# A change to a kernel

A Trainium2 kernel in Tile. Each change is traced through the code before it is run; then its result is given, and at the end why.

## The inputs

From the reference program:

~~~python
D_MODEL = 1024
BATCH = 1
SEQ = 1024
DEPTH = 1
DEC_BATCH = 8
DEC_SEQ = 16
PAST_LEN = 128
CHUNK = 64
MIX_WIDTH = D_MODEL
HEAD_DIM = 64
RWKV_WIDTH = MIX_WIDTH // 2
RWKV_HEADS = RWKV_WIDTH // HEAD_DIM
ATT_WIDTH = MIX_WIDTH - RWKV_WIDTH
ATT_HEADS = ATT_WIDTH // HEAD_DIM
DECAY_LORA = 64
ICLR_LORA = 64
GATE_LORA = 128
RWKV_COLS = 3 * RWKV_WIDTH + DECAY_LORA + ICLR_LORA + GATE_LORA
RWKV_SPLITS = [RWKV_WIDTH, 2 * RWKV_WIDTH, 3 * RWKV_WIDTH,
               3 * RWKV_WIDTH + DECAY_LORA, 3 * RWKV_WIDTH + DECAY_LORA + ICLR_LORA]
ATT_COLS = 3 * ATT_WIDTH
IN_COLS = RWKV_COLS + ATT_COLS
LEFT_CHUNKS = 8
ATT_WINDOW = LEFT_CHUNKS * CHUNK
BAND = ATT_WINDOW + CHUNK
REL_MAX = 128
N_REL = 2 * REL_MAX + 1
D_FF = 2816
NORM_EPS = 1e-5
GN_EPS = 64e-5
NEG_INF = -1e30
kernel_name = "rwkv7_chunkband_hymba_macaron_step"
_first_inputs = setup_inputs
_narrow_inputs = setup_inputs
~~~

The reference program's inputs, by name, type and shape:

~~~text
x_prompt: float32 [1, 1024, 1024]
x_sample: float32 [8, 16, 1024]
state_shift: float32 [1, 8, 1792]
state_wkv: float32 [1, 8, 8, 64, 64]
cache_attn_k: float32 [1, 8, 8, 128, 64]
cache_attn_v: float32 [1, 8, 8, 128, 64]
norm_ff1: float32 [1, 1024]
w_ff1_gate: float32 [1, 1024, 2816]
w_ff1_up: float32 [1, 1024, 2816]
w_ff1_down: float32 [1, 2816, 1024]
norm_mix: float32 [1, 1024]
w_in: float32 [1, 1024, 3328]
mu_shift: float32 [1, 1792]
w0: float32 [1, 512]
w_lora_up: float32 [1, 64, 512]
a0: float32 [1, 512]
a_lora_up: float32 [1, 64, 512]
g_lora_up: float32 [1, 128, 512]
k_k: float32 [1, 512]
k_a: float32 [1, 512]
r_k: float32 [1, 8, 64]
ln_x_w: float32 [1, 512]
ln_x_b: float32 [1, 512]
rel_bias: float32 [1, 8, 257]
w_out: float32 [1, 1024, 1024]
norm_ff2: float32 [1, 1024]
w_ff2_gate: float32 [1, 1024, 2816]
w_ff2_up: float32 [1, 1024, 2816]
w_ff2_down: float32 [1, 2816, 1024]
norm_final: float32 [1024]
~~~

## The kernel

This version passes the check below. Parts that the changes do not touch are left out, as marked.

~~~python
import math
from contextlib import ExitStack
import concourse.bass as bass
import concourse.tile as tile
from concourse import mybir
from concourse.masks import make_identity
from concourse._compat import with_exitstack
F32 = mybir.dt.float32
F32R = mybir.dt.float32r
AF = mybir.ActivationFunctionType
ALU = mybir.AluOpType
AX = mybir.AxisListType
PSUM = bass.MemoryType.PSUM
P = 128
DM = 1024
KC = DM // P
NPT = 8
NT = 9
T = NT * P
TG = 384
DFF = 2816
NF = DFF // P
NB, NQ = 8, 16
HD = 64
NPAIR = 4
NH = 2 * NPAIR
NRC = 14
L = 32
NG = 5
NCK = 8 * NG
SPAN = 1 + 1024 + NB * (NQ + 1)
DECAY = math.exp(-0.5)
NEG = -1e30
# ... lines 34 to 37 left out
def _flat(t):
    return t.rearrange("p c l -> p (c l)")
PARTS = ((0, 320), (640, 256))
HEAD_ORDER = (0, 2, 4, 6, 1, 3, 5, 7)
HEADS = (slice(0, HD), slice(HD, P))
QK = [(p, kind) for p in range(NPAIR) for kind in range(2)]
NQK = 8
def _bank(k, name):
    return k.psum.tile([P, 512], F32, tag=k.ptag, bufs=k.pbufs, name=name)
def _constants(k, a):
    nc = k.nc
    c = k.const
    def t(shape, name):
        return c.tile(shape, F32, tag=name, name=name)
    k.ident = t([P, P], "ident")
    make_identity(nc, k.ident)
    k.mhalf = t([P, 8], "mhalf")
    nc.gpsimd.memset(k.mhalf, -0.5)
    k.vec = t([P, V_N], "vec")
def _vectors(k, parts, queue):
    nc = k.nc
    r, n = parts[0][0], sum(x[1] for x in parts)
    rows = k.h.tile([n, P], F32, tag="vrows", bufs=1, name="vrows")
    for r0, m, ap in parts:
        queue.dma_start(rows[r0 - r:r0 - r + m, :], ap.rearrange("(c p) -> c p", p=P))
    ps = _bank(k, "ps_v")
    nc.tensor.transpose(ps[:, :n], rows, k.ident[:n, :n])
    nc.vector.tensor_copy(k.vec[:, r:r + n], ps[:, :n])
def _more_vectors(k, a):
    nc = k.nc
    def t(shape, name):
        return k.const.tile(shape, F32, tag=name, name=name)
# ... lines 70 to 80 left out
def _bias_tables(k, a):
# ... lines 82 to 84 left out
    room = k.xgp.tile([P, KC * TG], F32, tag="xg", bufs=6, name="room")
# ... lines 86 to 98 left out
    for p in range(NPAIR):
        yield
        buf = k.xgp.tile([P, KC * TG], F32, tag="xg", bufs=6, name="bias")
# ... lines 102 to 121 left out
def _split(k, dst, raw):
    k.nc.scalar.activation(dst[:, 0], raw, AF.Copy)
    k.nc.gpsimd.tensor_tensor(dst[:, 1], raw, dst[:, 0].bitcast(F32), ALU.subtract)
def _load_w(k, src, shape, rearr, **kw):
    raw = k.w.tile([P] + shape, F32, tag="raw", bufs=k.nraw, name="raw")
    k.wq.dma_start(raw, src.rearrange(rearr, **kw) if rearr else src)
    pool, nspl = k.spl
    d = pool.tile([P, 2] + shape, F32R, tag="spl", bufs=nspl, name="spl")
    _split(k, d, raw)
    return d
def _cols(k, w, f0):
    return _load_w(k, w[:, f0:f0 + P], [KC, P], "(c p) f -> p c f", p=P)
def _rms(k, x, junk):
    nc = k.nc
    ss = k.sm.tile([P, 1], F32, tag="ss", name="ss")
    rs = k.sm.tile([P, 1], F32, tag="rs", name="rs")
    nc.scalar.activation(junk, x, AF.Square, accum_out=ss)
    nc.vector.tensor_scalar(rs, ss, 1.0 / DM, 1e-5, ALU.mult, ALU.add)
    nc.gpsimd.tensor_tensor(ss, rs, k.mhalf[:, 0:1], ALU.pow)
    return ss
def _xg_tile(k):
    return k.xgp.tile([P, KC, TG], F32R, tag="xg", bufs=6, name="xg")
# ... lines 144 to 164 left out
def _mm_cols(k, ps, w, g):
    while len(k.xg) <= g:
        next(k.norm)
    hi, lo = k.xg[g]
    mm = k.nc.tensor.matmul
    for c in range(KC):
        mm(ps, w[:, 0, c], hi[:, c], start=c == 0, stop=False)
        mm(ps, w[:, 0, c], lo[:, c], start=False, stop=False)
        mm(ps, w[:, 1, c], hi[:, c], start=False, stop=c == KC - 1)
def _x_forms(k, part, xns):
    nc = k.nc
    o, n = PARTS[part]
    FX, FT = k.F[part]
    def turned(c, half):
        ps = k.turn(part, c)
        t = o + half * n
        end = t + n
        while t < end:
            i, r = divmod(t, P)
            m = min(P - r, end - t)
            at = t - o - half * n
            nc.tensor.transpose(ps[:, at:at + m], xns[i - o // P][r:r + m, c * P:c * P + P],
                                k.ident[r:r + m, r:r + m])
            t += m
        return ps[:, :n]
    for c in range(4):
        buf = k.bsp.tile([P, k.bsw], F32, tag=k.bst, bufs=k.nbs, name="bs")
# ... lines 192 to 207 left out
def _form_tile(pool, part, forms):
    return pool.tile([P, 2, forms, 4, PARTS[part][1]], F32R, tag=f"F{forms}", bufs=1, name="F")
def _w_forms(k, src):
    nc = k.nc
    raw = k.w.tile([P, KC, 2 * P], F32, tag="raw", bufs=2, name="raw")
# ... lines 213 to 215 left out
    def form(x):
        d = k.w.tile([P, 2, 4, P], F32R, tag="frm", bufs=7, name="frm")
        nc.scalar.activation(d[:, 0], x, AF.Copy)
        nc.gpsimd.tensor_tensor(d[:, 1], x, d[:, 0].bitcast(F32), ALU.subtract)
        return d
    def comb(x, y, op):
        d = k.w.tile([P, 4, P], F32, tag="cmb", bufs=3, name="cmb")
        nc.vector.tensor_tensor(d, x, y, op)
        return d
# ... lines 225 to 233 left out
def _gate_up(k, wg, wu, hd, m, between=None):
    nc = k.nc
    hs = [k.hx.tile([P, 2, 2, n], F32, tag=f"hs{p}", bufs=1, name="hs") for p, (o, n) in enumerate(PARTS)]
    for up, w in enumerate((wg, wu)):
# ... lines 238 to 246 left out
        for t, p in turns:
# ... lines 248 to 255 left out
            if new:
                tag = "a" if bank == "a" else "bc"
                st[bank] = k.psum.tile([P, 512], F32, tag=f"{tag}{p}", bufs=2, name="pa" if bank == "a" else "pb")[:, :n]
# ... lines 259 to 266 left out
            def keep(name):
                r = k.w.tile([P, 320], F32, tag="r", bufs=4, name="r")[:, :n]
                nc.scalar.activation(r, ps, AF.Copy, scale=scale)
                st[name] = r
            def whole(r, f, half):
                h = hs[p][:, f, half]
                y = k.hx.tile([P, k.ny], F32, tag="y", bufs=k.nyb, name="y")[:, :n]
                nc.vector.scalar_tensor_tensor(y, ps, scale, st[r], ALU.mult, ALU.add)
                if up:
                    nc.gpsimd.tensor_tensor(h, h, y, ALU.mult)
                else:
                    nc.scalar.activation(h, y, AF.Silu)
# ... lines 279 to 298 left out
def _gain(k, src, pool, tag):
    gain = pool.tile([P, DM], F32, tag=tag, bufs=1, name="gain")
    k.nc.scalar.dma_start(gain, src[None, :].to_broadcast([P, DM]))
    return gain
def _gate_up_banks(k, s, pool):
    k.psum = pool(s, "psum_a", space=PSUM)
    def turn(part, c):
        tag = ("a", "bc")[c // 4] + str(1 if part else c % 2)
        return k.psum.tile([P, 512], F32, tag=tag, bufs=2, name="ps_n")
    k.turn = turn
def _down_w(k, wd, f):
    raw = k.w.tile([P, DM], F32, tag="raw", bufs=k.nraw, name="raw")
    k.nc.sync.dma_start(raw, wd[f * P:(f + 1) * P, :])
    pool, n = k.dspl[f % len(k.dspl)]
    d = pool.tile([P, 2, DM], F32R, tag="spl", bufs=n, name="spl")
    _split(k, d, raw)
    return d
def _down(k, s, pool, wd, hd, xd, done, beside=(), then=None):
    nc = k.nc
    mm = nc.tensor.matmul
# ... lines 319 to 325 left out
    k.psum, k.ptag, k.pbufs = pool(s, "psum_b", space=PSUM), "g", 8
    def x_load(i):
        k.x.append(k.xp.tile([P, DM], F32, tag=f"x{i}", bufs=1, name="x"))
        nc.sync.dma_start(k.x[i], xd[i])
    k.x = []
    for m in range(NF // 2):
        raw = hp[0].tile([P, 2, T], F32, tag="hr", bufs=1, name="hr")
        nc.sync.dma_start(raw, hd[m])
        h = hp[m % 2].tile([P, 2, 2, T], F32R, tag="h", bufs=1, name="h")
# ... lines 335 to 360 left out
def _shift_mix(k, out, cur, prev, c):
    nc = k.nc
    nc.scalar.activation(out, prev, AF.Copy, scale=k.vec[:, V_MU + c:V_MU + c + 1])
    nc.vector.scalar_tensor_tensor(out, cur, k.omu[:, c:c + 1], out, ALU.mult, ALU.add)
def _sample_view(t):
    return t[:, 1025:SPAN].rearrange("p (b l) -> p b l", l=NQ + 1)
def _project(k, a):
    nc = k.nc
    mm = nc.tensor.matmul
    w = a["w_in"][0]
    io, pr = k.io, k.pr
    k.kso = io.tile([P, NH, HD], F32, tag="kso", bufs=1, name="kso")
    st = pr.tile([NB * NRC, P], F32, tag="st", bufs=1, name="st")
    nc.scalar.dma_start(st, a["state_shift"][0].rearrange("b (c p) -> (b c) p", p=P))
    ps = k.psum.tile([P, 512], F32, tag="g", name="ps_st")
    nc.tensor.transpose(ps[:, :NB * NRC], st, k.ident[:NB * NRC, :NB * NRC])
    stt = pr.tile([P, NB, NRC], F32, tag="stt", bufs=1, name="stt")
    nc.vector.tensor_copy(stt.rearrange("p b c -> p (b c)"), ps[:, :NB * NRC])
    last = pr.tile([P, NB + 1, NRC], F32, tag="last", bufs=1, name="last")
    def shifted(c):
        wt = k.first.pop(0) if k.first else _cols(k, w, c * P)
        pt = pr.tile([P, SPAN], F32, tag="pt", bufs=4, name="pt")
# ... lines 383 to 385 left out
        for g in range(3):
            ps = k.psum.tile([P, 512], F32, tag="g", name="ps_p")
# ... lines 388 to 397 left out
    def low(c, **kw):
        pt = shifted(c)
        sv = _sample_view(pt)
        m = pr.tile([P, T], F32, name="low", **kw)
        _shift_mix(k, m[:, :1024], pt[:, 1:1025], pt[:, 0:1024], c)
        ms = m[:, 1024:].rearrange("p (b l) -> p b l", l=NQ)
        _shift_mix(k, ms, sv[:, :, 1:], sv[:, :, :NQ], c)
        return m
# ... lines 406 to 423 left out
    ps = k.psum.tile([P, 512], F32, tag="g", name="ps_l")
    nl = (NB + 1) * NRC
    nc.tensor.transpose(ps[:nl, :P], last.rearrange("p b c -> p (b c)"), k.ident)
    lt = pr.tile([nl, P], F32, tag="st", bufs=1, name="lt")
# ... lines 428 to 430 left out
def _attention_inputs(k, a):
    nc = k.nc
    mm = nc.tensor.matmul
    io = k.io
    w = a["w_in"][0]
    for p, kind in QK[NQK:]:
        _attention_in(k, w, p, kind)
    _caches_out(k, "ck_s", k.kso)
    k.vd = k.tc.dram_tile([NT, P, 512], F32, name="vd")
    v0 = (NRC + 8) * P
    for half in range(2):
        cols = slice(v0 + 256 * half, v0 + 256 * half + 256)
        wv = [_load_w(k, w[4 * P * j:4 * P * (j + 1), cols], [4, 256], "(c p) f -> p c f", p=P) for j in range(2)]
        for i in range(NT):
            hi, lo = k.xg[i // 3]
            s = slice((i % 3) * P, (i % 3) * P + P)
            ps = k.psum.tile([P, 512], F32, tag="g", name="ps_av")
            for c in range(KC):
                wc = wv[c // 4]
                mm(ps[:, :256], hi[:, c, s], wc[:, 0, c % 4], start=c == 0, stop=False)
                mm(ps[:, :256], hi[:, c, s], wc[:, 1, c % 4], start=False, stop=False)
                mm(ps[:, :256], lo[:, c, s], wc[:, 0, c % 4], start=False, stop=c == KC - 1)
            t = io.tile([P, 4, HD], F32, tag="ev", bufs=4, name="vt")
            nc.scalar.activation(_flat(t), ps[:, :256], AF.Copy)
            hs = slice(4 * half, 4 * half + 4)
            k.aq.dma_start(k.vd[i, :, 256 * half:256 * half + 256], _flat(t))
            if 4 <= i < NPT:
                k.aq.dma_start(
                    k.o["cv_p"][0, 0, hs, (i - 4) * P:(i - 3) * P, :].rearrange("h t d -> t h d"), t)
            elif i == NPT:
                _caches_out(k, "cv_s", t, hs)
def _caches_out(k, name, t, heads=slice(0, NH)):
    for b in range(NB):
        k.aq.dma_start(k.o[name][0, b, heads].rearrange("h t d -> t h d"), t[b * NQ:(b + 1) * NQ])
def _attention_in(k, w, p, kind):
# ... lines 466 to 468 left out
    def tile(dt, name):
        return k.io.tile([P, TG], dt, tag="ev", bufs=4, name=name)
    d = k.tc.dram_tile([2, 2, HD, T], F32, name=f"qk{kind}{p}")
    (k.kd if kind else k.qd)[p] = d
    for g in range(3):
        s = slice(g * TG, g * TG + TG)
        ps = k.psum.tile([P, 512], F32, tag="g", name="ps_qk")
# ... lines 476 to 489 left out
        tiles = (4, 5) if g == 1 else (6, 7, 8)
        tp = k.psum.tile([P, 512], F32, tag="g", name="ps_ko")
# ... lines 492 to 501 left out
def _prepare_constants(k, a):
    nc = k.nc
    def t(shape, name):
        return k.pr.tile(shape, F32, tag=name, bufs=1, name=name)
    k.gmask = t([P, 2 * L], "gmask")
    nc.gpsimd.memset(k.gmask, 1.0)
    for q in range(4):
        s = slice(32 * q, 32 * q + 32)
        for half, op in ((slice(0, L), ALU.is_gt), (slice(L, 2 * L), ALU.is_ge)):
            nc.gpsimd.affine_select(
                out=k.gmask[s, half], in_=k.gmask[s, half], pattern=[[1, L]], compare_op=op,
                fill=0.0, base=0, channel_multiplier=-1)
    k.bones2 = t([P, 2], "bones2")
    nc.gpsimd.memset(k.bones2, 0.0)
    nc.gpsimd.memset(k.bones2[0:64, 0:1], 1.0)
    nc.gpsimd.memset(k.bones2[64:128, 1:2], 1.0)
    k.bones = t([P, P], "bones")
    nc.gpsimd.memset(k.bones, 0.0)
    for h in HEADS:
        nc.gpsimd.memset(k.bones[h, h], 1.0)
    k.scanm = {}
    for l in (L, NQ):
        m = t([P, 8, l], f"scan{l}")
        nc.gpsimd.memset(m, 1.0)
        nc.gpsimd.memset(m[:, :, 0:1], 0.0)
        k.scanm[l] = m
    k.lora = [t([P, 512], "lora_w"), t([P, 512], "lora_a")]
    for j, name in enumerate(("w_lora_up", "a_lora_up")):
        nc.gpsimd.memset(k.lora[j], 0.0)
        nc.sync.dma_start(k.lora[j][HEADS[j]], a[name][0])
    k.gw = t([P, 512], "lora_g")
    nc.sync.dma_start(k.gw, a["g_lora_up"][0])
def _rwkv_prepare(k, p, low, pr, pk, pv):
    for g in range(NG):
        q = _prepare_tokens(k, p, g, low, pr, pk, pv)
        _prepare_more(k)
        k.begun.append(q)
def _prepare_more(k):
    if k.scaled:
        _prepare_products(k, k.scaled.pop(0))
    if k.begun:
        _prepare_chunks(k, k.begun[0])
        k.scaled.append(k.begun.pop(0))
def _prep_bank(k, name):
    return k.psr.tile([P, 512], F32, tag="r", bufs=3, name=name)
def _prepare_tokens(k, p, g, low, pr, pk, pv):
    nc = k.nc
    mm = nc.tensor.matmul
# ... lines 550 to 552 left out
    cs = slice(p * P, p * P + P)
# ... lines 554 to 557 left out
    def tmp(name, l=ln):
        return k.pr.tile([P, 8, l], F32, tag="t", bufs=k.nt, name=name)
# ... lines 560 to 594 left out
    q.rn = k.pr.tile([P, 4], F32, tag="rn", bufs=2, name="rn")
# ... lines 596 to 598 left out
def _prepare_chunks(k, q):
    nc = k.nc
    mm = nc.tensor.matmul
    p, g = q.p, q.g
    cs = slice(p * P, p * P + P)
# ... lines 604 to 606 left out
    def col(r0):
        return k.vec[:, r0 + p:r0 + p + 1]
    def unit(name):
        return k.pr.tile([P, 8, 2 * L], F32, tag="u", bufs=k.nu, name=name)
    rnb = k.pr.tile([P, 4, HD], F32, tag="t", bufs=k.nt, name="rnb")
# ... lines 612 to 629 left out
def _prepare_products(k, q):
    nc = k.nc
    mm = nc.tensor.matmul
    p, g, ar, kb = q.p, q.g, q.ar, q.kb
    cs = slice(p * P, p * P + P)
# ... lines 635 to 637 left out
    def col(r0):
        return k.vec[:, r0 + p:r0 + p + 1]
    def unit(name):
        return k.pr.tile([P, 8, 2 * L], F32, tag="u", bufs=k.nu, name=name)
# ... lines 642 to 662 left out
    vt = k.pr.tile([P, 2, P], F32, tag="vtok", bufs=2, name="vtok")
# ... lines 664 to 669 left out
    mm(pb, k.bones, r, start=True, stop=True)
    gb = k.pr.tile([P, 2, 8 * L], F32, tag="u", bufs=k.nu, name="gb")
# ... lines 672 to 677 left out
def _invert(k, *parts):
    nc = k.nc
    am = k.iv.tile([P, L, L], F32, tag="inv_a", bufs=k.niv, name="inv_a")
    w = k.iv.tile([P, L, L], F32, tag="inv_w", bufs=k.niv, name="inv_w")
    n, rows = 0, []
    for p, g0, g1 in parts:
        rows.append(slice(n, n + 16 * (g1 - g0)))
        n += 16 * (g1 - g0)
        nc.sync.dma_start(am[rows[-1]], k.ad[p][g0:g1].rearrange("g h c s t -> (g h c) s t"))
    nc.gpsimd.memset(w, 0.0)
    nc.gpsimd.memset(_flat(w)[:, 0:L * L:L + 1], 1.0)
    for s in range(L - 1):
        r, m = s + 1, L - 1 - s
        u = k.iv.tile([P, r, m], F32, tag="inv_t", bufs=2, name="inv_t")
        nc.vector.tensor_tensor(u[:n], w[:n, 0:r, s:s + 1].to_broadcast([n, r, m]),
                                am[:n, s:s + 1, s + 1:].to_broadcast([n, r, m]), ALU.mult)
        nc.vector.tensor_tensor(w[:n, 0:r, s + 1:], w[:n, 0:r, s + 1:], u[:n], ALU.add)
    for (p, g0, g1), r in zip(parts, rows):
        nc.sync.dma_start(k.inv[p][:, g0:g1].rearrange("s g x t -> (g x) s t"), w[r])
def _chunk_constants(k, a):
    nc = k.nc
    def t(shape, name):
        return k.rw.tile(shape, F32, tag=name, bufs=1, name=name)
    k.wst = [t([P, NPAIR, 2, 2, P], f"wst{i}") for i in range(2)]
    for w in k.wst:
        nc.vector.tensor_copy(w[0:HD].rearrange("r p e i (h d) -> r (p e i h) d", d=HD),
                              k.ident[0:HD, None, 0:HD].to_broadcast([HD, 4 * NH, HD]))
def _rwkv_load(k, i):
    nc = k.nc
    rw = k.rw
    g, j = divmod(i, 2)
    cj = slice(4 * j, 4 * j + 4)
    q = _K()
    if j == 0:
        k.tt = rw.tile([P, 2, 8, L], F32, tag="tt", bufs=2, name="tt")
        nc.sync.dma_start(k.tt.rearrange("s a c t -> s (a c t)"), k.inv[:, :, g].rearrange("b s x t -> (b s) (x t)"))
    q.tt = k.tt[:, :, cj]
    q.mov = rw.tile([P, 4, NH, HD], F32, tag="mov", bufs=2, name="mov")
    nc.sync.dma_start(q.mov[HD:HD + L].rearrange("r c h d -> r c (h d)"),
                      k.vmd[g][:, j].rearrange("(c r) x -> r c x", r=L))
    q.wout = rw.tile([P, NH, 4, 2 * L], F32, tag="wout", bufs=2, name="wout")
    nc.sync.dma_start(q.wout[0:HD], k.ard[g].rearrange("(h d) c l -> d h c l", d=HD)[:, :, cj])
    nc.sync.dma_start(q.wout[HD:P].rearrange("r h c l -> r h (c l)"), k.grd[g][:, :, cj].rearrange("h r c l -> r h (c l)"))
    q.wst = k.wst[i % 2]
    for e in range(2):
        nc.sync.dma_start(q.wst[HD:P, :, e].rearrange("r p i x -> r p (i x)"),
                          k.wsd[g][:, HEADS[e], 2 * j:2 * j + 2].rearrange("p r i x -> r p (i x)"))
    n = 4 * (L if g < 4 else NQ)
    t0 = 256 * g + j * n
    q.gb = rw.tile([P, NPAIR, 2, n], F32, tag="gb", bufs=2, name="gb")
    nc.sync.dma_start(q.gb.rearrange("p b g t -> p (b g) t"), k.gb[:, :, :, t0:t0 + n].rearrange("p b g t -> p (b g) t"))
    return q
def _post_bank(k, name):
    return k.psc.tile([P, 512], F32, tag="p", bufs=1, name=name)
def _sample_states(k, a, j, mov):
    nc = k.nc
    for p in range(NPAIR):
        sin = k.rw.tile([P, 4, HD], F32, tag="sin", bufs=4, name="sin")
        nc.sync.dma_start(sin, a["state_wkv"][0, 4 * j:4 * j + 4, 2 * p:2 * p + 2].rearrange("b h v k -> (h v) b k"))
        ps = _post_bank(k, "ps_si")
        for b in range(4):
            nc.tensor.transpose(ps[0:HD, b * P:(b + 1) * P], sin[:, b], k.ident)
        nc.scalar.copy(mov[0:HD, :, 2 * p:2 * p + 2].rearrange("r b h d -> r b (h d)"),
                       ps[0:HD].rearrange("p (b x) -> p b x", x=P))
def _rwkv_run(k, a, i, pq, q, nq):
    nc = k.nc
    mm = nc.tensor.matmul
    rw = k.rw
    q.y = rw.tile([P, 4, 2, HD], F32, tag="y", bufs=2, name="y")
    post = iter(()) if pq is None else _rwkv_post(k, i - 1, pq)
    fin = None
    if i == 7:
        fin = rw.tile([HD, 1, NH, HD], F32, tag="y", bufs=2, name="fin")
    for c in range(4):
        cc = 4 * i + c
        mov, wout = q.mov[:, c], q.wout[:, :, c]
        wst = q.wst[:, :, c % 2, c // 2].rearrange("r p (h d) -> r p h d", d=HD)
        pw, pu = (k.cbank[:, 128 * j:128 * j + 128].rearrange("p (a d) -> p a d", a=2)
                  for j in (cc % 2, 1 - cc % 2))
        px = k.cbank[:, 256:].rearrange("p (a d) -> p a d", a=NPAIR)
        for hh in HEAD_ORDER:
            s = slice(L * (hh // 2), L * (hh // 2) + L)
            mm(pw[s, hh % 2], wout[0:HD + L, hh, 0:L], mov[0:HD + L, hh], start=True, stop=True)
        wx = rw.tile([P, 2, HD], F32, tag="wx", bufs=2, name="wx")
        nc.vector.tensor_copy(wx, pw)
        for hh in HEAD_ORDER:
            s = slice(L * (hh // 2), L * (hh // 2) + L)
            mm(pu[s, hh % 2], q.tt[s, hh % 2, c], wx[s, hh % 2], start=True, stop=True)
        for j in range(4):
            copy = nc.scalar.copy if j % 2 else nc.vector.tensor_copy
            copy(mov[HD + L:P, 2 * j:2 * j + 2], pu[L * j:L * j + L])
        for hh in range(NH):
            mm(px[HEADS[hh % 2], hh // 2], wst[:, hh // 2, hh % 2], mov[:, hh], start=True, stop=True)
        py = _post_bank(k, "ps_yc")[:, :P].rearrange("p (a d) -> p a d", a=2)
        for hh in HEAD_ORDER:
            s = slice(L * (hh // 2), L * (hh // 2) + L)
            mm(py[s, hh % 2], wout[:, hh, L:], mov[:, hh], start=True, stop=True)
        if i == 7 and c == 3:
            nxt = fin[:, 0]
        elif i >= 8:
            nxt = mov[0:HD]
        else:
            nxt = q.mov[0:HD, c + 1] if c < 3 else nq.mov[0:HD, 0]
        for h in range(2):
            s = HEADS[h]
            nc.vector.tensor_tensor(nxt[:, h:NH:2], px[s],
                                    k.pc[s, :, cc:cc + 1].to_broadcast([HD, NPAIR, HD]), ALU.mult)
        nc.scalar.copy(q.y[:, c], py)
        next(post, None)
        if c == 1 and 7 <= i < 2 * NG - 1:
            _sample_states(k, a, i - 7, nq.mov)
    if i == 2 * NG - 1:
        for _ in _rwkv_post(k, i, q):
            pass
    if i == 7:
        _state_out(k, fin, lambda p: k.o["wkv_p"][0, 0:1, 2 * p:2 * p + 2])
    elif i >= 8:
        b0 = 4 * (i - 8)
        _state_out(k, q.mov, lambda p: k.o["wkv_s"][0, b0:b0 + 4, 2 * p:2 * p + 2])
def _state_out(k, st, dst):
    nc = k.nc
    n = st.shape[1]
    for p in range(NPAIR):
        ps = _post_bank(k, "ps_so")
        for b in range(n):
            nc.tensor.transpose(ps[:, b * HD:(b + 1) * HD], st[0:HD, b, 2 * p:2 * p + 2].rearrange("r h d -> r (h d)"),
                                k.ident[0:HD, 0:HD])
        so = k.rw.tile([P, 4, HD], F32, tag="so", bufs=2, name="so")
        nc.scalar.activation(_flat(so[:, :n]), ps[:, :n * HD], AF.Copy)
        nc.sync.dma_start(dst(p).rearrange("b h v k -> (h v) b k"), so[:, :n])
def _rwkv_post(k, i, q):
    nc = k.nc
    rw = k.rw
    ln = L if i < 8 else NQ
    y = q.y.rearrange("p c a d -> p (c a) d")
    m = rw.tile([P, NH], F32, tag="gn_m", bufs=2, name="gn_m")
    nc.vector.tensor_reduce(m, y, AX.X, ALU.add)
    nc.vector.tensor_scalar(m, m, 1.0 / HD, None, ALU.mult)
    nc.gpsimd.tensor_tensor(y, y, m[:, :, None].to_broadcast([P, NH, HD]), ALU.subtract)
    sq = rw.tile([P, NH, HD], F32, tag="gn_sq", bufs=1, name="gn_sq")
    nc.scalar.activation(sq, y, AF.Square)
    yield
    s = rw.tile([P, NH], F32, tag="gn_s", bufs=2, name="gn_s")
    nc.vector.tensor_reduce(s, sq, AX.X, ALU.add)
    nc.vector.tensor_scalar(s, s, 1.0 / HD, 64e-5, ALU.mult, ALU.add)
    nc.gpsimd.tensor_tensor(s, s, k.mhalf, ALU.pow)
    nc.gpsimd.tensor_tensor(y, y, s[:, :, None].to_broadcast([P, NH, HD]), ALU.mult)
    yield
    yield
    y = q.y.rearrange("p c a d -> p c (a d)")
    ps = _post_bank(k, "ps_y")
    for c in range(4):
        nc.tensor.transpose(ps[:, c * P:(c + 1) * P], y[:, c], k.ident)
    o = rw.tile([P, NPAIR, 4 * ln], F32, tag="yo", bufs=1, name="yo")
    src = ps.rearrange("p (c b l) -> p b c l", c=4, l=L)[:, :, :, :ln]
    for b in range(NPAIR):
        nc.vector.tensor_tensor(o[:, b].rearrange("p (c l) -> p c l", l=ln), src[:, b],
                                q.gb[:, b, 0].rearrange("p (c l) -> p c l", l=ln), ALU.mult)
    nc.gpsimd.tensor_tensor(o, o, q.gb[:, :, 1], ALU.add)
    t0 = 128 * i if i < 8 else 1024 + 64 * (i - 8)
    t, c0 = divmod(t0, TG)
    nc.sync.dma_start(k.mixd[t][:, 0:NPAIR, c0:c0 + 4 * ln], o)
    yield
def _rwkv(k, a):
    _chunk_constants(k, a)
    k.cbank = k.psc.tile([P, 512], F32, tag="c", bufs=1, name="ps_c")
    n = 2 * NG
    pq, q = None, _rwkv_load(k, 0)
    k.nc.vector.memset(q.mov[0:HD, 0], 0.0)
    for i in range(n):
        nq = _rwkv_load(k, i + 1) if i + 1 < n else None
        _rwkv_run(k, a, i, pq, q, nq)
        pq, q = q, nq
        yield
def _attention_load(k, p):
    at = k.at
    dq = k.aq
    q = _K()
    q.ks = [at.tile([P, T], F32R, tag="kt", bufs=4, name="kt") for h in range(2)]
    q.v = at.tile([P, NT, P], F32, tag="v", bufs=2, name="v")
    q.bias = at.tile([P, 4, 256], F32, tag="bias", bufs=k.nbias, name="bias")
    q.qs = []
    for c in range(3):
        s = slice(TG * c, TG * c + TG)
        q.qs.append(at.tile([P, 2, 2, TG], F32R, tag="q", bufs=3, name="q"))
        for half in HEADS:
            dq.dma_start(q.qs[c][half].rearrange("d j h t -> d (j h) t").bitcast(F32),
                           k.qd[p][:, :, :, s].rearrange("j h d t -> d (j h) t"))
        if c == 0 or p == 0:
            cols = s if p == 0 else slice(0, T)
            for h in range(2):
                for j in range(2):
                    dq.dma_start(q.ks[h][HEADS[j], cols].bitcast(F32), k.kd[p][j, h, :, cols])
            i = slice(3 * c, 3 * c + 3) if p == 0 else slice(0, NT)
            dq.dma_start(q.v[:, i], k.vd[i, :, p * P:p * P + P].rearrange("i t d -> t i d"))
        if c == 0:
            dq.dma_start(q.bias, k.bias[p])
    return q
def _sample_load(k, p, a, q):
    at = k.at
    qn = at.tile([P, 4, 2, NQ], F32, tag="qs", bufs=1, name="qs")
    k.aq.dma_start(qn.rearrange("p b e l -> p (b e l)"), k.qs[p])
    q.qz = at.tile([P, 4, 2, 2, NQ], F32, tag="z", bufs=1, name="qz")
# ... lines 881 to 883 left out
    q.ck = at.tile([P, NB, 2, HD], F32, tag="ck", bufs=1, name="ck")
    q.cv = at.tile([P, NB, 2, HD], F32, tag="cv", bufs=1, name="cv")
# ... lines 886 to 888 left out
    q.kc = at.tile([P, NB, P], F32, tag="kc", bufs=1, name="kc")
def _sample_keys(k, q, b):
    ps = k.psum.tile([P, 512], F32, tag="a", bufs=2, name="ps_kc")
    for j in range(4):
        k.nc.tensor.transpose(ps[:, j * P:j * P + P], q.ck[:, b + j].rearrange("p h d -> p (h d)"), k.ident)
    k.nc.vector.tensor_copy(_flat(q.kc[:, b:b + 4]), ps)
def _attention_scores(k, q, i, h):
    nc = k.nc
    mm = nc.tensor.matmul
    at = k.at
# ... lines 899 to 901 left out
    def scores(ps, c0, n):
        for j in range(2):
            mm(ps, q.qs[i // 3][:, j, h, t:t + P], q.ks[h][:, c0:c0 + n], start=j == 0, stop=j == 1)
    ps = k.psum.tile([P, 1024], F32, tag="s", bufs=2, name="ps_s")
# ... lines 906 to 923 left out
    nm = at.tile([P, 1], F32, tag="nm", bufs=4, name="nm")
    nc.vector.tensor_reduce(nm, ps[:, :n], AX.X, ALU.max, negate=True)
    u.e = at.tile([P, 5 * P], F32, tag="e", bufs=2, name="e")
    sm = at.tile([P, 1], F32, tag="sum", bufs=4, name="sum")
# ... lines 928 to 931 left out
def _attention_turn(k, u):
    nc = k.nc
    u.pt = k.at.tile([P, 5 * P], F32, tag="ptr", bufs=4, name="ptr")
    for c0 in range(0, u.n, 512):
        c1 = min(u.n, c0 + 512)
        pp = k.psum.tile([P, 512], F32, tag="a", bufs=2, name="ps_pt")
        for j in range(c0, c1, P):
            nc.tensor.transpose(pp[:, j - c0:j - c0 + P], u.e[:, j:j + P], k.ident)
        nc.scalar.copy(u.pt[:, c0:c1], pp[:, :c1 - c0])
def _attention_out(k, p, us):
    nc = k.nc
    mm = nc.tensor.matmul
    po = k.psum.tile([P, 512], F32, tag="a", bufs=2, name="ps_o")
# ... lines 945 to 960 left out
    if j == 0:
        k.am = k.at.tile([P, 3, P], F32, tag="am", bufs=2, name="am")
# ... lines 963 to 965 left out
def _attention(k, a):
    units = [(p, i, h) for p in range(NPAIR) for i in range(NT) for h in range(2)]
    done = []
    q = nq = None
    for n in range(len(units) + 2):
        if n < len(units):
            p, i, h = units[n]
            if (i, h) == (0, 0):
                q = nq or _attention_load(k, p)
                nq = None
                _sample_load(k, p, a, q)
            elif (i, h) == (4, 0) and p + 1 < NPAIR:
                nq = _attention_load(k, p + 1)
            done.append(_attention_scores(k, q, i, h))
            if h == 1 and i in (5, 6):
                _sample_keys(k, q, 4 * (i - 5))
        if 0 <= n - 1 < len(units):
            _attention_turn(k, done[n - 1])
        if n >= 2 and units[n - 2][2] == 1:
            _attention_out(k, units[n - 2][0], done[n - 3:n - 1])
        yield
def _out_weights(k, w, cs):
    return [_load_w(k, w[c * P:(c + 1) * P, :], [DM], None) for c in cs]
def _mix_load(k, x, xd, i):
    g, j = divmod(i, 3)
    mix = k.w.tile([P, KC, P], F32, tag="raw", bufs=k.nraw, name="mix")
    k.nc.sync.dma_start(mix, k.mixd[g][:, :, j * P:j * P + P])
    k.nc.sync.dma_start(x, xd[i])
    return mix
def _mix_split(k, mix):
    nc = k.nc
    s = k.mxp.tile([P, 2, KC, P], F32R, tag="mx", bufs=2, name="mx")
    nc.scalar.activation(s[:, 0], mix, AF.Copy)
    nc.vector.tensor_tensor(s[:, 1], mix, s[:, 0].bitcast(F32), ALU.subtract)
    return s
def _out_proj(k, ws, s, x, steps=((0, KC),)):
    nc = k.nc
    mm = nc.tensor.matmul
    bank = [k.psum.tile([P, 512], F32, tag="g", name="ps_wo") for n in range(2)]
# ... lines 1005 to 1017 left out
def tile_encoder_step(ctx: ExitStack, tc: tile.TileContext, *aps):
# ... lines 1019 to 1026 left out
    def pool(stack, name, side="left", **kw):
        kw.setdefault("bufs", 1)
        return stack.enter_context(tc.tile_pool(name=name, side=side, reuse_waits="tile", **kw))
    def x_rows(i):
        return a["x_prompt"][0, i * P:(i + 1) * P, :] if i < NPT else a["x_sample"].rearrange("b t d -> (b t) d")
    k.const = ctx.enter_context(tc.tile_pool(name="const", bufs=1))
    k.sm = ctx.enter_context(tc.tile_pool(name="sm", bufs=4))
    xd = [tc.dram_tile([P, DM], F32, name=f"xd{i}") for i in range(NT)]
    k.pc = k.const.tile([P, NPAIR, NCK], F32, name="pc")
# ... lines 1036 to 1040 left out
    k.inv = tc.dram_tile([NPAIR, L, NG, 16, L], F32, name="inv")
    k.gb = tc.dram_tile([P, NPAIR, 2, T], F32, name="gb")
    k.mixd = [tc.dram_tile([P, KC, TG], F32, name=f"mix{g}") for g in range(3)]
    with ExitStack() as s_rw, ExitStack() as s_xg:
        hd = [tc.dram_tile([P, 2, T], F32, name=f"hd{m}") for m in range(NF // 2)]
        w = [a[f"w_ff1_{name}"][0] for name in ("gate", "up", "down")]
        with ExitStack() as sr, ExitStack() as s:
# ... lines 1048 to 1058 left out
            def norm_part(p):
                xns = []
                for i in (range(5), range(5, 9))[p]:
                    x = k.w.tile([P, DM], F32, tag="frm", bufs=7, name="xn")
                    nc.sync.dma_start(x, x_rows(i))
                    junk = k.hx.tile([P, 4 * 320], F32, tag="hs0", bufs=1, name="junk")
                    rs = _rms(k, x, junk[:, :DM])
                    nc.vector.scalar_tensor_tensor(x, x, rs, gain, ALU.mult, ALU.mult)
                    xns.append(x)
                return xns
# ... lines 1069 to 1079 left out
        with ExitStack() as s:
            k.xg = []
            norm = None
            def rooms():
                t = k.hp[1].tile([P, 2 * 2 * T], F32, tag="h", bufs=1, name="xn")
                for j in range(4):
                    yield t[:, j * DM:(j + 1) * DM]
                t = k.hp[0].tile([P, 2 * T], F32, tag="hr", bufs=1, name="xn")
                for j in range(2):
                    yield t[:, j * DM:(j + 1) * DM]
                k.first = [_cols(k, a["w_in"][0], c * P) for c in (12, 13)]
                t = k.w.tile([P, 2 * DM], F32, tag="spl", bufs=3, name="xn")
                for j in range(2):
                    yield t[:, j * DM:(j + 1) * DM]
                yield k.w.tile([P, DM], F32, tag="raw", bufs=k.nraw, name="xn")
            def done(i):
                nc.scalar.dma_start(xd[i], k.x[i])
                if i in (2, 5, 8):
                    next(norm)
                if i in (4, 7):
                    next(norm)
            def then():
                nonlocal norm
                norm = _norm_t(k, V_MIX, rooms())
            _down(k, s, pool, w[2], hd, [x_rows(i) for i in range(NT)], done, _bias_tables(k, a), then)
            k.norm = norm
        s_pr = ExitStack()
        k.pr = pool(s_pr, "pr")
        k.psr = pool(s_pr, "psum_r", space=PSUM, bufs=3)
        k.io = pool(s_xg, "io", "right")
        k.psum = pool(s_xg, "psum_g", space=PSUM, side="right", bufs=5)
        k.pbufs = 5
        k.iv = pool(s_xg, "iv", "right")
        k.niv = 2
        k.wq = nc.sync
        _prepare_constants(k, a)
        _project(k, a)
        s_pr.close()
        _invert(k, (3, 0, 2))
        _invert(k, (2, 2, NG), (3, 2, NG))
        k.rw = pool(s_rw, "rw")
        k.psc = pool(s_rw, "psum_c", space=PSUM)
        chain = _rwkv(k, a)
        for _ in range(3):
            next(chain)
        _attention_inputs(k, a)
        s_xg.close()
        k.nraw, k.nspl = 2, 4
        s3 = ctx.enter_context(ExitStack())
        k.w = pool(s3, "w3", "right")
        k.spl = (k.w, k.nspl)
        with ExitStack() as s:
            k.at = pool(s, "at", "right")
            k.psum = pool(s, "psum_a", space=PSUM, side="right")
            k.nbias = 2
            k.aq = nc.gpsimd
            units = _attention(k, a)
            for _ in chain:
                for _ in range(6):
                    next(units, None)
            ws = _out_weights(k, a["w_out"][0], range(k.nspl))
            for _ in units:
                pass
    hd = [tc.dram_tile([P, 2, T], F32, name=f"he{m}") for m in range(NF // 2)]
    w = [a[f"w_ff2_{name}"][0] for name in ("gate", "up", "down")]
    with ExitStack() as s:
# ... lines 1146 to 1149 left out
        with ExitStack() as sx:
            xa = pool(sx, "xa")
            k.mxp = k.bsp = pool(sx, "mx")
            k.bst, k.nbs, k.bsw = "bs", 1, 4 * PARTS[0][1]
            s_ps = s.enter_context(ExitStack())
            k.psum, k.ptag, k.pbufs = pool(s_ps, "psum3", space=PSUM, bufs=8), "g", 8
            k.turn = lambda part, c: _bank(k, "ps_n")
            s_wx = ExitStack()
            k.wx = pool(s_wx, "wx", "right")
            k.spl = (k.wx, KC - k.nspl)
            xs = [xa.tile([P, DM], F32, tag=f"x{i}", name="x") for i in range(5)]
            xs += [k.hx.tile([P, 4 * n], F32, tag=f"hs{p}", bufs=1, name="x")[:, :DM] for p, (o, n) in enumerate(PARTS)]
            xs += [k.hx.tile([P, DM], F32, tag="y", bufs=2, name="x") for _ in range(2)]
# ... lines 1163 to 1170 left out
            for i in range(NT):
# ... lines 1172 to 1183 left out
                rs = _rms(k, x, k.mxp.tile([P, 4 * 320], F32, tag="bs", bufs=1, name="junk")[:, :DM])
# ... lines 1185 to 1201 left out
    with ExitStack() as s:
        def finish(i):
            y = k.w.tile([P, DM], F32, tag="raw", bufs=k.nraw, name="y")
            rs = _rms(k, k.x[i], y)
            nc.vector.scalar_tensor_tensor(y, k.x[i], rs, gain, ALU.mult, ALU.mult)
            if i < NPT:
                nc.sync.dma_start(o["y_p"][0, i * P:(i + 1) * P, :], y)
            else:
                nc.sync.dma_start(o["y_s"].rearrange("b t d -> (b t) d"), y)
# ... lines 1211 to 1213 left out
        gain = gp.tile([P, DM], F32, tag="gain", bufs=1, name="gain")
        nc.sync.dma_start(gain, a["norm_final"][None, :].to_broadcast([P, DM]))
        _down(k, s, pool, w[2], hd, xd, finish)
_INS = ["x_prompt", "x_sample", "state_shift", "state_wkv", "cache_attn_k", "cache_attn_v",
# ... lines 1218 to 1220 left out
_OUTS = [(1, 1024, 1024), (8, 16, 1024),
         (1, 1, 1792), (1, 1, 8, 64, 64), (1, 1, 8, 512, 64), (1, 1, 8, 512, 64),
         (1, 8, 1792), (1, 8, 8, 64, 64), (1, 8, 8, 16, 64), (1, 8, 8, 16, 64)]
def kernel(**inputs):
# ... lines 1225 to 1231 left out
    for name in _INS:
        a = _np.ascontiguousarray(inputs[name])
        arrays[f"in_{name}_dram"] = a
        args.append(nc.dram_tensor(f"in_{name}_dram", a.shape, _mybir.dt.from_np(a.dtype), kind="ExternalInput").ap())
    for i, shape in enumerate(_OUTS):
        args.append(nc.dram_tensor(f"out_{i}_dram", shape, _mybir.dt.float32, kind="ExternalOutput").ap())
# ... lines 1238 to 1242 left out
~~~

## The check

Each version is built for the chip and then run in the instruction-level simulator with its race detector on. The run must end, and the outputs must be finite and agree with the reference within bounds. A version can fail by a data race, a semaphore race, a deadlock, NaN or inf, wrong values, a read of memory that it has not written, or a refusal by the build. The simulator fills memory that was never written with NaN and refuses most reads of bytes that still belong to an earlier tile. Tile gives a tile its slot at its first write; tiles of one tag take their slots in the order in which the code first writes them, while other ready work may be reordered; a deadlock over slots is found when the kernel is built. The race detector takes semaphore waits and drains, with what follows from them, as order. Queue order serves between TensorE's matmuls and transposes, except in the row-tile case below; on another engine it does not order a compute instruction's write after an earlier compute instruction's read, whatever the distance. It also counts as data races, when nothing orders them, two engines on one PSUM bank and 32-partition quadrant, reads included; two matmuls from different row tiles of one tiling mode into one bank and quadrant; and two Pool instructions in which different Q7 cores both read or both write the same 16 partitions, the cores being counted from each operand's start partition. A wait on an engine's compute instruction covers its earlier compute instructions. Most reads of SBUF or PSUM bytes last written under another tensor's name are refused, padding included.

## Change 1, to the kernel above

~~~diff
--- before.py
+++ after.py
@@ -694,106 +694,83 @@
         nc.vector.tensor_tensor(w[:n, 0:r, s + 1:], w[:n, 0:r, s + 1:], u[:n], ALU.add)
     for (p, g0, g1), r in zip(parts, rows):
         nc.sync.dma_start(k.inv[p][:, g0:g1].rearrange("s g x t -> (g x) s t"), w[r])
-def _chunk_constants(k, a):
-    nc = k.nc
-    def t(shape, name):
-        return k.rw.tile(shape, F32, tag=name, bufs=1, name=name)
-    k.wst = [t([P, NPAIR, 2, 2, P], f"wst{i}") for i in range(2)]
-    for w in k.wst:
-        nc.vector.tensor_copy(w[0:HD].rearrange("r p e i (h d) -> r (p e i h) d", d=HD),
-                              k.ident[0:HD, None, 0:HD].to_broadcast([HD, 4 * NH, HD]))
-def _rwkv_load(k, i):
-    nc = k.nc
-    rw = k.rw
+def _state_weights(k, rw, n):
+    ws = [rw.tile([P, NPAIR, 2, 2, P], F32, tag=f"wst{i}", bufs=1, name=f"wst{i}") for i in range(n)]
+    for w in ws:
+        k.nc.vector.tensor_copy(w[0:HD].rearrange("r p e i (h d) -> r (p e i h) d", d=HD),
+                                k.ident[0:HD, None, 0:HD].to_broadcast([HD, 4 * NH, HD]))
+    return ws
+def _rwkv_load(k, i, rw, wst, bufs):
+    nc = k.nc
     g, j = divmod(i, 2)
     cj = slice(4 * j, 4 * j + 4)
     q = _K()
     if j == 0:
-        k.tt = rw.tile([P, 2, 8, L], F32, tag="tt", bufs=2, name="tt")
-        nc.sync.dma_start(k.tt.rearrange("s a c t -> s (a c t)"), k.inv[:, :, g].rearrange("b s x t -> (b s) (x t)"))
-    q.tt = k.tt[:, :, cj]
-    q.mov = rw.tile([P, 4, NH, HD], F32, tag="mov", bufs=2, name="mov")
+        k.tt[g] = rw.tile([P, 2, 8, L], F32, tag="tt", bufs=bufs, name="tt")
+        nc.sync.dma_start(k.tt[g].rearrange("s a c t -> s (a c t)"), k.inv[:, :, g].rearrange("b s x t -> (b s) (x t)"))
+    q.tt = k.tt[g][:, :, cj]
+    q.mov = rw.tile([P, 4, NH, HD], F32, tag="mov", bufs=bufs, name="mov")
     nc.sync.dma_start(q.mov[HD:HD + L].rearrange("r c h d -> r c (h d)"),
                       k.vmd[g][:, j].rearrange("(c r) x -> r c x", r=L))
-    q.wout = rw.tile([P, NH, 4, 2 * L], F32, tag="wout", bufs=2, name="wout")
+    q.wout = rw.tile([P, NH, 4, 2 * L], F32, tag="wout", bufs=bufs, name="wout")
     nc.sync.dma_start(q.wout[0:HD], k.ard[g].rearrange("(h d) c l -> d h c l", d=HD)[:, :, cj])
     nc.sync.dma_start(q.wout[HD:P].rearrange("r h c l -> r h (c l)"), k.grd[g][:, :, cj].rearrange("h r c l -> r h (c l)"))
-    q.wst = k.wst[i % 2]
+    q.wst = wst[i % len(wst)]
     for e in range(2):
         nc.sync.dma_start(q.wst[HD:P, :, e].rearrange("r p i x -> r p (i x)"),
                           k.wsd[g][:, HEADS[e], 2 * j:2 * j + 2].rearrange("p r i x -> r p (i x)"))
+    return q
+def _gates_load(k, i, q, rw):
+    nc = k.nc
+    g, j = divmod(i, 2)
     n = 4 * (L if g < 4 else NQ)
     t0 = 256 * g + j * n
-    q.gb = rw.tile([P, NPAIR, 2, n], F32, tag="gb", bufs=2, name="gb")
+    q.gb = rw.tile([P, NPAIR, 2, n], F32, tag="gb", bufs=1, name="gb")
     nc.sync.dma_start(q.gb.rearrange("p b g t -> p (b g) t"), k.gb[:, :, :, t0:t0 + n].rearrange("p b g t -> p (b g) t"))
-    return q
 def _post_bank(k, name):
     return k.psc.tile([P, 512], F32, tag="p", bufs=1, name=name)
 def _sample_states(k, a, j, mov):
     nc = k.nc
     for p in range(NPAIR):
-        sin = k.rw.tile([P, 4, HD], F32, tag="sin", bufs=4, name="sin")
+        sin = k.rw.tile([P, 4, HD], F32, tag="sin", bufs=2, name="sin")
         nc.sync.dma_start(sin, a["state_wkv"][0, 4 * j:4 * j + 4, 2 * p:2 * p + 2].rearrange("b h v k -> (h v) b k"))
         ps = _post_bank(k, "ps_si")
         for b in range(4):
             nc.tensor.transpose(ps[0:HD, b * P:(b + 1) * P], sin[:, b], k.ident)
         nc.scalar.copy(mov[0:HD, :, 2 * p:2 * p + 2].rearrange("r b h d -> r b (h d)"),
                        ps[0:HD].rearrange("p (b x) -> p b x", x=P))
-def _rwkv_run(k, a, i, pq, q, nq):
+def _chunk(k, bank, i, c, q, nxt):
     nc = k.nc
     mm = nc.tensor.matmul
     rw = k.rw
-    q.y = rw.tile([P, 4, 2, HD], F32, tag="y", bufs=2, name="y")
-    post = iter(()) if pq is None else _rwkv_post(k, i - 1, pq)
-    fin = None
-    if i == 7:
-        fin = rw.tile([HD, 1, NH, HD], F32, tag="y", bufs=2, name="fin")
-    for c in range(4):
-        cc = 4 * i + c
-        mov, wout = q.mov[:, c], q.wout[:, :, c]
-        wst = q.wst[:, :, c % 2, c // 2].rearrange("r p (h d) -> r p h d", d=HD)
-        pw, pu = (k.cbank[:, 128 * j:128 * j + 128].rearrange("p (a d) -> p a d", a=2)
-                  for j in (cc % 2, 1 - cc % 2))
-        px = k.cbank[:, 256:].rearrange("p (a d) -> p a d", a=NPAIR)
-        for hh in HEAD_ORDER:
-            s = slice(L * (hh // 2), L * (hh // 2) + L)
-            mm(pw[s, hh % 2], wout[0:HD + L, hh, 0:L], mov[0:HD + L, hh], start=True, stop=True)
-        wx = rw.tile([P, 2, HD], F32, tag="wx", bufs=2, name="wx")
-        nc.vector.tensor_copy(wx, pw)
-        for hh in HEAD_ORDER:
-            s = slice(L * (hh // 2), L * (hh // 2) + L)
-            mm(pu[s, hh % 2], q.tt[s, hh % 2, c], wx[s, hh % 2], start=True, stop=True)
-        for j in range(4):
-            copy = nc.scalar.copy if j % 2 else nc.vector.tensor_copy
-            copy(mov[HD + L:P, 2 * j:2 * j + 2], pu[L * j:L * j + L])
-        for hh in range(NH):
-            mm(px[HEADS[hh % 2], hh // 2], wst[:, hh // 2, hh % 2], mov[:, hh], start=True, stop=True)
-        py = _post_bank(k, "ps_yc")[:, :P].rearrange("p (a d) -> p a d", a=2)
-        for hh in HEAD_ORDER:
-            s = slice(L * (hh // 2), L * (hh // 2) + L)
-            mm(py[s, hh % 2], wout[:, hh, L:], mov[:, hh], start=True, stop=True)
-        if i == 7 and c == 3:
-            nxt = fin[:, 0]
-        elif i >= 8:
-            nxt = mov[0:HD]
-        else:
-            nxt = q.mov[0:HD, c + 1] if c < 3 else nq.mov[0:HD, 0]
-        for h in range(2):
-            s = HEADS[h]
-            nc.vector.tensor_tensor(nxt[:, h:NH:2], px[s],
-                                    k.pc[s, :, cc:cc + 1].to_broadcast([HD, NPAIR, HD]), ALU.mult)
-        nc.scalar.copy(q.y[:, c], py)
-        next(post, None)
-        if c == 1 and 7 <= i < 2 * NG - 1:
-            _sample_states(k, a, i - 7, nq.mov)
-    if i == 2 * NG - 1:
-        for _ in _rwkv_post(k, i, q):
-            pass
-    if i == 7:
-        _state_out(k, fin, lambda p: k.o["wkv_p"][0, 0:1, 2 * p:2 * p + 2])
-    elif i >= 8:
-        b0 = 4 * (i - 8)
-        _state_out(k, q.mov, lambda p: k.o["wkv_s"][0, b0:b0 + 4, 2 * p:2 * p + 2])
+    cc = 4 * i + c
+    mov, wout = q.mov[:, c], q.wout[:, :, c]
+    wst = q.wst[:, :, c % 2, c // 2].rearrange("r p (h d) -> r p h d", d=HD)
+    pw, pu = (bank[:, 128 * j:128 * j + 128].rearrange("p (a d) -> p a d", a=2)
+              for j in (cc % 2, 1 - cc % 2))
+    px = bank[:, 256:].rearrange("p (a d) -> p a d", a=NPAIR)
+    for hh in HEAD_ORDER:
+        s = slice(L * (hh // 2), L * (hh // 2) + L)
+        mm(pw[s, hh % 2], wout[0:HD + L, hh, 0:L], mov[0:HD + L, hh], start=True, stop=True)
+    wx = rw.tile([P, 2, HD], F32, tag="wx", bufs=2, name="wx")
+    nc.vector.tensor_copy(wx, pw)
+    for hh in HEAD_ORDER:
+        s = slice(L * (hh // 2), L * (hh // 2) + L)
+        mm(pu[s, hh % 2], q.tt[s, hh % 2, c], wx[s, hh % 2], start=True, stop=True)
+    for j in range(4):
+        copy = nc.scalar.copy if j % 2 else nc.vector.tensor_copy
+        copy(mov[HD + L:P, 2 * j:2 * j + 2], pu[L * j:L * j + L])
+    for hh in range(NH):
+        mm(px[HEADS[hh % 2], hh // 2], wst[:, hh // 2, hh % 2], mov[:, hh], start=True, stop=True)
+    py = _post_bank(k, "ps_yc")[:, :P].rearrange("p (a d) -> p a d", a=2)
+    for hh in HEAD_ORDER:
+        s = slice(L * (hh // 2), L * (hh // 2) + L)
+        mm(py[s, hh % 2], wout[:, hh, L:], mov[:, hh], start=True, stop=True)
+    for h in range(2):
+        s = HEADS[h]
+        nc.vector.tensor_tensor(nxt[:, h:NH:2], px[s],
+                                k.pc[s, :, cc:cc + 1].to_broadcast([HD, NPAIR, HD]), ALU.mult)
+    nc.scalar.copy(q.y[:, c], py)
 def _state_out(k, st, dst):
     nc = k.nc
     n = st.shape[1]
@@ -802,7 +779,7 @@
         for b in range(n):
             nc.tensor.transpose(ps[:, b * HD:(b + 1) * HD], st[0:HD, b, 2 * p:2 * p + 2].rearrange("r h d -> r (h d)"),
                                 k.ident[0:HD, 0:HD])
-        so = k.rw.tile([P, 4, HD], F32, tag="so", bufs=2, name="so")
+        so = k.rw.tile([P, 4, HD], F32, tag="sin", bufs=2, name="so")
         nc.scalar.activation(_flat(so[:, :n]), ps[:, :n * HD], AF.Copy)
         nc.sync.dma_start(dst(p).rearrange("b h v k -> (h v) b k"), so[:, :n])
 def _rwkv_post(k, i, q):
@@ -814,7 +791,7 @@
     nc.vector.tensor_reduce(m, y, AX.X, ALU.add)
     nc.vector.tensor_scalar(m, m, 1.0 / HD, None, ALU.mult)
     nc.gpsimd.tensor_tensor(y, y, m[:, :, None].to_broadcast([P, NH, HD]), ALU.subtract)
-    sq = rw.tile([P, NH, HD], F32, tag="gn_sq", bufs=1, name="gn_sq")
+    sq = rw.tile([P, NH, HD], F32, tag="yo", bufs=1, name="gn_sq")
     nc.scalar.activation(sq, y, AF.Square)
     yield
     s = rw.tile([P, NH], F32, tag="gn_s", bufs=2, name="gn_s")
@@ -839,16 +816,45 @@
     nc.sync.dma_start(k.mixd[t][:, 0:NPAIR, c0:c0 + 4 * ln], o)
     yield
 def _rwkv(k, a):
-    _chunk_constants(k, a)
-    k.cbank = k.psc.tile([P, 512], F32, tag="c", bufs=1, name="ps_c")
-    n = 2 * NG
-    pq, q = None, _rwkv_load(k, 0)
+    bank = k.psc.tile([P, 512], F32, tag="c", bufs=1, name="ps_c")
+    wst = _state_weights(k, k.rw, 2)
+    pq, q = None, _rwkv_load(k, 0, k.rw, wst, 2)
     k.nc.vector.memset(q.mov[0:HD, 0], 0.0)
-    for i in range(n):
-        nq = _rwkv_load(k, i + 1) if i + 1 < n else None
-        _rwkv_run(k, a, i, pq, q, nq)
+    fin = None
+    for i in range(8):
+        nq = _rwkv_load(k, i + 1, k.rw, wst, 2) if i < 7 else None
+        q.y = k.rw.tile([P, 4, 2, HD], F32, tag="y", bufs=2, name="y")
+        post = iter(())
+        if pq is not None:
+            _gates_load(k, i - 1, pq, k.rw)
+            post = _rwkv_post(k, i - 1, pq)
+        if i == 7:
+            fin = k.rw.tile([HD, 1, NH, HD], F32, tag="y", bufs=2, name="fin")
+        for c in range(4):
+            nxt = q.mov[0:HD, c + 1] if c < 3 else nq.mov[0:HD, 0] if i < 7 else fin[:, 0]
+            _chunk(k, bank, i, c, q, nxt)
+            next(post, None)
+            yield
         pq, q = q, nq
-        yield
+    _gates_load(k, 7, pq, k.rw)
+    for _ in _rwkv_post(k, 7, pq):
+        pass
+    _state_out(k, fin, lambda p: k.o["wkv_p"][0, 0:1, 2 * p:2 * p + 2])
+def _rwkv_samples(k, a, rw, psum):
+    bank = psum.tile([P, 512], F32, tag="cs", bufs=1, name="ps_cs")
+    wst = _state_weights(k, rw, 1)
+    for i in range(8, 2 * NG):
+        q = _rwkv_load(k, i, rw, wst, 1)
+        q.y = rw.tile([P, 4, 2, HD], F32, tag="y", bufs=1, name="y")
+        _sample_states(k, a, i - 8, q.mov)
+        for c in range(4):
+            _chunk(k, bank, i, c, q, q.mov[0:HD, c])
+            yield
+        _gates_load(k, i, q, k.rw)
+        for _ in _rwkv_post(k, i, q):
+            pass
+        b0 = 4 * (i - 8)
+        _state_out(k, q.mov, lambda p: k.o["wkv_s"][0, b0:b0 + 4, 2 * p:2 * p + 2])
 def _attention_load(k, p):
     at = k.at
     dq = k.aq
@@ -1109,7 +1115,8 @@
         k.io = pool(s_xg, "io", "right")
         k.psum = pool(s_xg, "psum_g", space=PSUM, side="right", bufs=5)
         k.pbufs = 5
-        k.iv = pool(s_xg, "iv", "right")
+        s_iv = ExitStack()
+        k.iv = pool(s_iv, "iv", "right")
         k.niv = 2
         k.wq = nc.sync
         _prepare_constants(k, a)
@@ -1119,9 +1126,17 @@
         _invert(k, (2, 2, NG), (3, 2, NG))
         k.rw = pool(s_rw, "rw")
         k.psc = pool(s_rw, "psum_c", space=PSUM)
+        k.tt = {}
         chain = _rwkv(k, a)
-        for _ in range(3):
-            next(chain)
+        next(chain)
+        s_iv.close()
+        with ExitStack() as s:
+            streams = _rwkv_samples(k, a, pool(s, "rw2"), pool(s, "psum_s", space=PSUM))
+            for n in range(1, 16):
+                next(chain)
+                if n % 2:
+                    next(streams)
+            next(streams, None)
         _attention_inputs(k, a)
         s_xg.close()
         k.nraw, k.nspl = 2, 4
@@ -1135,7 +1150,7 @@
             k.aq = nc.gpsimd
             units = _attention(k, a)
             for _ in chain:
-                for _ in range(6):
+                for _ in range(2):
                     next(units, None)
             ws = _out_weights(k, a["w_out"][0], range(k.nspl))
             for _ in units:
~~~

### Trace

1. The diff, hunk by hunk.
   - `_chunk_constants` becomes `_state_weights(k, rw, n)`, with tags `wst0` and `wst1`.
   - `_rwkv_load` takes `rw`, `wst` and `bufs`; `k.tt` becomes a dict keyed by g.
   - `_gates_load` is split out of the load, and tag `gb` goes from bufs=2 to bufs=1 in `k.rw`.
   - `sin` goes from 4 to 2 slots, and `so` now uses tag `sin`.
   - `_rwkv_run` becomes `_chunk`, with the bank passed in.
   - `gn_sq` moves into tag `yo`, bufs=1.
   - `_rwkv` covers i=0..7 and yields per chunk. The new `_rwkv_samples` covers i=8,9 with pool `rw2` and PSUM tag `cs`.
   - The driver closes `iv` early, interleaves the two generators, and lowers the attention ratio from 6 to 2.

2. Space in SBUF, in KiB per partition.
   - Old `rw`: wst 16, tt 4, mov 16, wout 16, gb 8, sin 4, y 4, wx 1, so 2, gn_sq 2, yo 2, which is 75. The `iv` pool beside it is inv_a 8, inv_w 8, inv_t 2 (largest r*m is 16*16), which is 18. The sum is 93.
   - New `rw`: 16+4+16+16, gb 4, sin 2, y 4, wx 1, yo 2, which is 65. `rw2`: wst 8, tt 2, mov 8, wout 8, y 2, which is 28. The sum is 93.
   - In bytes both are 95232, plus the same `gn_m` and `gn_s`. `s_iv.close()` comes before `rw2` opens, and `iv` was the last pool opened on the right, so stack order holds. The peak is unchanged.

3. PSUM banks. `psum_g` has 5 of tag `g`, `psum_c` has `c` and `p`, and `psum_s` has `cs`: 5+2+1 = 8. `psum_r` closed with `s_pr`. In attention `s` takes 4 banks, `a` 2 and `psum_c` 2, which is 8, with `psum_s` closed by then. It fits.

4. Is anything read before it is written? For i=8, `divmod` gives g=4, j=0, so `k.tt[4]` is made; i=9 reuses it. `k.inv[:, :, 4]` is filled by `_invert` calls emitted earlier. `mov[0:HD]` for the samples comes from `_sample_states`, called before the first `_chunk`. Rows 64..95 come from the load, and rows 96..127 from the `pu` copies. `wst[0:HD]` comes from the identity copy. The prompt's first `mov` has its memset, and `fin` is written by chunk 31. Every read has a writer under the same name.

5. Interleaving by hand. The first `next(chain)` emits chunk 0, and loop trip n emits chunk n (i = n//4, c = n%4). The streams advance at odd n:
   - n=1: load 8, states, sample chunk c=0.
   - n=3, 5, 7: sample chunks c=1, 2, 3, each stopping at the `yield` after `_chunk`.
   - n=9: the stream resumes at `_gates_load(k, 8, q, k.rw)`, the whole `_rwkv_post(k, 8, q)`, `_state_out`, then load 9 and chunk 0 of 9.
   - n=11, 13, 15: chunks 1..3 of 9. The final `next(streams, None)` does post 9.

6. What does the chain hold open at n=9? Chunk 9 is i=2, c=1. At trip 8 the chain ran `_gates_load(k, 1, pq, k.rw)`, first-writing a `gb` tile, call it G1. `_rwkv_post(k, 1, pq)` is advanced once per chunk:
   - c=0 goes up to the square into `gn_sq`.
   - c=1 does the reduction of `sq` and the normalisation.
   - c=2 crosses the bare second `yield`.
   - c=3 does the `ps_y` transposes, `o`, and the only reads of `q.gb`.

   So G1 is read only by code emitted at trip 11, and stays live across trip 9.

7. Is `sq` in tag `yo` a problem here? At trip 9 the chain's second `next(post)` has already emitted `tensor_reduce(s, sq, ...)` before the streams resume. The chain's `yo` slot can therefore be freed independently of the stream. This shared tag alone does not block.

8. Can the stream's `gb` tile, G8, get a slot at trip 9? Both calls use `rw.tile([P, NPAIR, 2, n], F32, tag="gb", bufs=1, name="gb")` with `rw` = `k.rw`. There is one slot and G1 has it, so the DMA into G8 waits for G1's release. That release needs the chain's post-1 instructions `nc.vector.tensor_tensor(o[:, b]..., q.gb[:, b, 0]...)` and `nc.gpsimd.tensor_tensor(o, o, q.gb[:, :, 1], ALU.add)`.

9. Can those chain instructions run before G8 is loaded? The chain's `o` and `ps_y` are first written at trip 11.
   - Tag `yo`, bufs=1, in code order after chain `sq` 1: stream `sq` 8 and stream `o` 8 (trip 9), then chain `o` 1 (trip 11). Chain `o` 1 needs stream `o` 8 written and released.
   - Stream `o` 8 is written by the multiply with `q.gb[:, b, 0]` of G8, so it needs G8 loaded.
   - Tag `p`, bufs=1, repeats it: stream `ps_y` 8 comes before `py` of chunks 10 and 11 and chain `ps_y` 1. Stream `ps_y` 8 is freed only after stream `o` 8 has read it.

   The cycle: G8 load → release of G1 → chain `o` 1 → slot `yo` (and `p`) after stream `o` 8 → G8 load.

10. Could reordering of ready work break it? The tags' first writes stay in code order: G1 before G8, stream `o` 8 before chain `o` 1. Moving other ready work creates no second `gb`, `yo` or `p` slot. No printed line gives G1 another release, so the cycle does not depend on timing.

11. The other places.
   - Post 9 of the samples is emitted after trip 15, where chunk 15 is c=3. The chain's post for i=2 has finished reading its `gb`, and the next `_gates_load` belongs to trip 16, so that merge closes.
   - `wx` with bufs=2 and the `sin`/`so` sharing have short lives inside one resume.
   - `cs` and `c` are different banks, so the two recurrences do not meet there.
   - The attention loop only takes fewer units per trip and drains the rest afterwards.

12. Weighing. Space, banks and operands are unchanged or legal, and no unwritten read appears. The `gb` cycle at trip 9 is certain on every schedule that keeps the tags' order, and it is met while the kernel is built. The forecast is a deadlock over slots: `gb` held by the prompt's post 1, against `yo` and `p` held by the sample's post 8.

Verdict before the run: it deadlocks (chance of passing: 4 in 100).

### Result

The version deadlocked.

~~~text
DeadlockException: Deadlock detected!
Tile mov_13107 (needed by I-13108, InstDMACopy from kernel.py::713) is waiting for a slot of tag 'mov' (without tag= or offset=, a tile's tag is its name) of pool 'rw2' (bufs=1); all of that tag's slots are held by mov_12450.
Tile tt_14631 (needed by I-14632, InstDMACopy from kernel.py::710) is waiting for a slot of tag 'tt' (without tag= or offset=, a tile's tag is its name) of pool 'rw' (bufs=2); all of that tag's slots are held by tt_12658, tt_13327.
Tile ps_so_13075 (needed by I-13076, InstMatmult from kernel.py::780) is waiting for a slot of tag 'p' of pool 'psum_c' (bufs=1); all of that tag's slots are held by ps_y_13063.
Tile gb_13050 (needed by I-13051, InstDMACopy from kernel.py::729) is waiting for a slot of tag 'gb' (without tag= or offset=, a tile's tag is its name) of pool 'rw' (bufs=1); all of that tag's slots are held by gb_12953.
Tile mov_13329 (needed by I-13330, InstDMACopy from kernel.py::713) is waiting for a slot of tag 'mov' (without tag= or offset=, a tile's tag is its name) of pool 'rw' (bufs=2); all of that tag's slots are held by mov_12660, mov_12945.
Tile wout_13331 (needed by I-13332, InstDMACopy from kernel.py::716) is waiting for a slot of tag 'wout' (without tag= or offset=, a tile's tag is its name) of pool 'rw' (bufs=2); all of that tag's slots are held by wout_12662, wout_12947.
If the tiles on a line above must be live at the same time, raise bufs= for their tag or give some of them another tag.
  line 1253, in kernel: with _tile.TileContext(nc) as tc:
~~~

## Trying a fix

Steps 5 to 9 found this fault. In the message, `gb_13050` is the sample gate tile, waiting for the one `gb` slot of `rw` held by `gb_12953`, from the prompt's post 1. `ps_y_13063` consequently holds tag `p`, blocking `ps_so_13075` and, behind it, `mov_13107`.

~~~diff
--- before.py
+++ after.py
@@ -802,4 +802,5 @@
     yield
     yield
+    _gates_load(k, i, q, rw)
     y = q.y.rearrange("p c a d -> p c (a d)")
     ps = _post_bank(k, "ps_y")
@@ -827,5 +828,4 @@
         post = iter(())
         if pq is not None:
-            _gates_load(k, i - 1, pq, k.rw)
             post = _rwkv_post(k, i - 1, pq)
         if i == 7:
@@ -837,5 +837,4 @@
             yield
         pq, q = q, nq
-    _gates_load(k, 7, pq, k.rw)
     for _ in _rwkv_post(k, 7, pq):
         pass
@@ -851,5 +850,4 @@
             _chunk(k, bank, i, c, q, q.mov[0:HD, c])
             yield
-        _gates_load(k, i, q, k.rw)
         for _ in _rwkv_post(k, i, q):
             pass
~~~

Each `gb` tile is now loaded, read by the multiply and the add, and finished within one resume of `_rwkv_post`, so trip 9 meets no open `gb`. Tags `yo`, `p`, `gn_s` and `sin` also have no life crossing a stream's resume there. One slot still serves and no byte is added to the 93 KiB. What remains is a race or a further slot wait in the interleaving that the build had not reached; none shows in the printed lines. Chance of passing: 84 in 100.

The patched version passed the check.

The run confirms that loading the gates inside `_rwkv_post`, where they are first used, ends the deadlock; it was not run on a chip. The patch cures the fault for the check and keeps the interleaving, the closed `iv` pool and `bufs=1`. It gives up the early place of the gate load in the code: the load now stands just before the first use. The printed code shows no second place to mend.

## Why change 1 failed

The deciding rule comes from the check's description: tiles of one tag are first written in code order, so a one-slot tile still unread when one generator yields makes another generator that asks for its tag wait for those reads. It is a deadlock here because the reads themselves wait, over `p`, for the post of the generator that asked. Before the change, tag `gb` had two slots, and one chain made every gate load and ran every post. Its gate tiles did stay unread over its yields, and the attention generator ran between some of them, but in the printed lines that generator asks for no `gb`, `yo` or `p` of the chain's pools, so no post of another generator could come between a gate load and its reads.

On a chip. The build stops while the instructions are being ordered, so no program exists and nothing reaches a chip.

The trace in hindsight. The forecast reached the real cause. Steps 5, 6, 8 and 9 decided it and hold. The message does not list `yo`, so that leg of step 9 is unconfirmed, while its `p` leg is confirmed. Step 12 is wrong that the sample's post 8 holds `yo`: its `sq` was read before its `ps_y` could be written, and its `o`, whose first write needs the sample's gates, has no slot yet. Recounted, 75+18 and 65+28 are both 93 KiB, 95232 bytes, and the PSUM sums are 8 banks.

Step 4 rests partly on left-out lines: the printed `_invert` calls cover only pairs 2 and 3. The patched version passed with the same pools, tags and slot counts, which settles the space and unwritten-read doubts for its own order. No second fault showed.

To carry over. When two generators are interleaved over shared tags, list the tiles each still has to read at every yield, and count them against `bufs`. If the other's next run asks for a slot that such a tile holds, check that the reads which free it do not themselves wait, through data or through a tag's order, for the work behind that request.
